# A change to a kernel

A Trainium2 kernel in Tile. Each change is traced through the code before it is run; then its result is given, and at the end why.

## The inputs

From the reference program:

~~~python
D_MODEL = 1024
BATCH = 1
SEQ = 256
DEPTH = 1
N_MEM = 256
NORM_EPS = 1e-6
NEG_INF = -1e30
MIX_WIDTH = D_MODEL
MOBA_WIDTH = MIX_WIDTH // 2
RET_WIDTH = MIX_WIDTH - MOBA_WIDTH
MOBA_HEAD_DIM = 64
MOBA_HEADS = MOBA_WIDTH // MOBA_HEAD_DIM
MOBA_BLOCK = 256
MOBA_TOPK = 3
MOBA_Q_BLOCK = 32
ROPE_THETA = 500000.0
ROPE_DIM = MOBA_HEAD_DIM // 4
RET_HEADS = 4
RET_V_DIM = RET_WIDTH // RET_HEADS
RET_QK_DIM = RET_V_DIM // 2
RET_CHUNK = 128
RET_THETA = 10000.0
CROSS_HEADS = 4
CROSS_HEAD_DIM = D_MODEL // CROSS_HEADS
D_FF = -(-8 * D_MODEL // (3 * 256)) * 256
W_MQ = MOBA_WIDTH
W_MK = MOBA_WIDTH
W_MV = MOBA_WIDTH
W_RQ = RET_HEADS * RET_QK_DIM
W_RK = RET_HEADS * RET_QK_DIM
W_RV = RET_WIDTH
W_RG = RET_WIDTH
IN_PROJ_WIDTH = W_MQ + W_MK + W_MV + W_RQ + W_RK + W_RV + W_RG
DEPTH_2 = 2
Q_BLOCK = 128
D_FF_2 = 4 * D_MODEL
N_EVEN = (DEPTH_2 + 1) // 2
N_ODD = DEPTH_2 // 2
A_HEADS = 8
A_HEAD_DIM = 64
A_WIDTH = A_HEADS * A_HEAD_DIM
A_ROT_DIM = A_HEAD_DIM // 4
def setup_inputs(seed=0):
    out = dict(first_inputs(seed))
    for name, value in second_inputs(seed + 1).items():
        if name != "x":
            out[name + "_2"] = value
    return out
def setup_inputs(seed=0):
    import zlib
    import numpy as np
    out = dict(_drawn_inputs(seed))
    spreads = {}
    factors = {'norm_mix_pre_2': 2.751,
     'norm_mix_post_2': 4.777,
     'norm_ffn_pre_2': 4.437,
     'norm_ffn_post_2': 4.962,
     'odd_q_norm_2': 8.0,
     'odd_kv_norm_2': 6.608}
    for name, (base, spread) in spreads.items():
        noise = np.random.default_rng([zlib.crc32(name.encode()), seed]).standard_normal(out[name].shape)
        drawn = base * np.exp(spread * noise) if base else spread * noise
        out[name] = __import__('jax').numpy.asarray(drawn.astype(out[name].dtype))
    for name, factor in factors.items():
        out[name] = (out[name] * factor).astype(out[name].dtype)
    return out
~~~

## The kernel

This version passes the check below. Parts that the changes do not touch are left out, as marked.

~~~python
import math
from contextlib import ExitStack
import numpy as np
import concourse.bass as bass
import concourse.tile as tile
from concourse import mybir
F32 = mybir.dt.float32
F32R = mybir.dt.float32r
BF = mybir.dt.bfloat16
I32 = mybir.dt.int32
AF = mybir.ActivationFunctionType
ALU = mybir.AluOpType
AX = mybir.AxisListType
PSUM = bass.MemoryType.PSUM
P = 128
S = 256
NB = S // P
DM = 1024
EPS = 1e-6
NEG = -1e30
GONE = -3e38
THETA = 500000.0
F_SWI = 2816
F_MLP = 4096
CHAIN = 6
_C = {}
# ... lines 27 to 31 left out
N_CONST = _n
def constants():
    c = np.zeros((P, N_CONST), np.float32)
    def put(name, a):
        lo, hi = _C[name]
        c[:, lo:hi] = np.asarray(a, np.float32).reshape(-1, hi - lo)
# ... lines 38 to 49 left out
    def tables(inv):
        ang = (pos[:, None] * inv[None, :].astype(f)).astype(f)
        cc, ss = np.cos(ang), np.sin(ang)
        cc = np.concatenate([cc, cc], 1).reshape(NB, P, -1).transpose(1, 0, 2)
        ss = np.concatenate([-ss, ss], 1).reshape(NB, P, -1).transpose(1, 0, 2)
        return cc.reshape(P, -1), ss.reshape(P, -1)
# ... lines 56 to 64 left out
def _cols(*spans):
    return np.concatenate([np.arange(a, b) for a, b in spans])
def _wide(kts, widths, nk=2):
    out, c = [], 0
    for w in widths:
        out += [(k, min(nk, kts - k), c, c + w) for k in range(0, kts, nk)]
        c += w
    return out
def _down(kts, per_group, nk=2):
    return [(k, nk, c, c + 512) for g in range(0, kts, per_group) for c in (0, 512)
            for k in range(g, g + per_group, nk)]
_W5 = [512] * 8
WEIGHTS = {
# ... lines 78 to 99 left out
PRE = {
# ... lines 101 to 104 left out
COLS = {}
# ... lines 106 to 110 left out
N_COLS = _n
GAINS = {
# ... lines 113 to 116 left out
def pack(w, cols, blocks):
    if cols is not None:
        w = w[:, cols]
    parts = []
    for k, nk, a, b in blocks:
        t = w[k * P:(k + nk) * P, a:b].reshape(nk, P, b - a).transpose(1, 0, 2)
        parts.append(t.ravel())
    return np.ascontiguousarray(np.concatenate(parts))
class Group:
    def __init__(self, kern, name, n, pool=None, bufs=None):
        self.kern, self.name, self.n, self.pool, self.bufs = kern, name, n, pool, bufs
        self.got = []
    def __getitem__(self, i):
        while len(self.got) <= i:
            self.got.append(self.kern.wblock(self.name, self.pool, self.bufs))
        return self.got[i]
class Later:
    def __init__(self):
        self.hi = self.lo = self.r = None
class Kern:
    def __init__(self, tc, ins, out, ctx, debug=None):
        self.tc, self.nc, self.ins, self.out, self.ctx = tc, tc.nc, ins, out, ctx
        self.debug = debug
        pool = lambda n, b, **k: ctx.enter_context(tc.tile_pool(name=n, bufs=b, **k))
# ... lines 141 to 151 left out
        self.due = []
    def after(self, n, fn):
        d = [n, fn]
        self.due.append(d)
        return d
    def tick(self):
        for d in self.due:
            d[0] -= 1
        while True:
            ready = [d for d in self.due if d[0] <= 0]
            if not ready:
                return
            self.due.remove(ready[0])
            ready[0][1]()
    def flush(self):
        while self.due:
            self.due.pop(0)[1]()
    def need(self, handles):
        for d in handles:
            if any(d is x for x in self.due):
                self.due = [x for x in self.due if x is not d]
                d[1]()
    @staticmethod
    def take(gen, n=1):
        for _ in range(n):
            if next(gen, gen) is gen:
                return False
        return True
    @staticmethod
    def run_all(gen):
        for _ in gen:
            pass
    def wblock(self, name, pool=None, bufs=None):
        nc = self.nc
        k, nk, a, b = WEIGHTS[name][3][self.widx[name]]
# ... lines 187 to 190 left out
        src = self.ins["W_" + name]
        raw = self.wraw.tile([P, nk * n], F32, name="wraw", tag="wraw")
        nc.sync.dma_start(raw, bass.AP(tensor=src.tensor, offset=src.offset + off, ap=[[nk * n, P], [1, nk * n]]))
        pool = pool or self.whl
        hi = pool.tile([P, nk * n], F32R, name="whi", tag="whi", bufs=bufs)
        lo = pool.tile([P, nk * n], F32R, name="wlo", tag="wlo", bufs=bufs)
# ... lines 197 to 200 left out
    def gain(self, name, n=DM):
        inp, layer = GAINS[name]
        g = self.ins[inp]
        t = self.gpool.tile([P, n], F32, name="gain", tag="gain")
        self.nc.sync.dma_start(t, bass.AP(tensor=g.tensor, offset=g.offset + layer * n, ap=[[0, P], [1, n]]))
        return t
    def col(self, name):
        a, b = COLS[name]
        return self.gcols[:, a:b]
    def c(self, name):
        a, b = _C[name]
        return self.consts[:, a:b]
    def st(self, n=1):
        return self.small.tile([P, n], F32, name="st", tag=f"st{n}", bufs=16 if n == 1 else 6)
    def rsqrt(self, ms, n=1):
        r = self.st(n)
        self.nc.gpsimd.tensor_tensor(r, ms, self.mhalf[:, :n], op=ALU.pow)
        return r
    def times(self, r, by):
        t = self.st()
        self.nc.vector.tensor_scalar(t, r, by, None, op0=ALU.mult)
        return t
    def mean_sq(self, parts, n, scale=None):
        nc = self.nc
        sums = []
        sc = float(n) ** -0.5
        if scale is not None:
            sc = self.times(scale, sc)
        for x in parts:
            junk = self.scr.tile([P, 512], BF, name="junk", tag="junk", bufs=2)
            s = self.st()
            nc.scalar.activation(junk[:, :x.shape[1]], x, AF.Square, scale=sc, accum_out=s)
            sums.append(s)
        e = self.st()
        if len(sums) == 2:
            nc.vector.scalar_tensor_tensor(e, sums[0], EPS, sums[1], op0=ALU.add, op1=ALU.add)
        else:
            nc.vector.tensor_scalar(e, sums[0], EPS, None, op0=ALU.add)
        return self.rsqrt(e)
    def tp(self):
        return self.psum.tile([P, 4, P], F32, name="tp", tag="tp", bufs=2)
    def split(self, hi, lo, src, a, m, g=None):
        nc = self.nc
        tp = self.tp()
        for j in range(m):
            nc.tensor.transpose(tp[:, j, :], src(j), self.ident)
        s = slice(a, a + m)
        t = tp[:, :m, :]
        if g is not None:
            t = self.scr.tile([P, 4, P], F32, name="xg", tag="xg", bufs=4)[:, :m, :]
            nc.vector.tensor_mul(t, tp[:, :m, :], g[:, :, None].to_broadcast([P, m, P]))
        nc.scalar.activation(hi[:, s, :], t, AF.Copy)
        nc.vector.tensor_sub(lo[:, s, :], t, hi[:, s, :].bitcast(F32))
    def parts(self, n, name="h", pool=None, bufs=2):
        h = Later()
        pool = pool or self.act
        h.hi = pool.tile([P, n, P], F32R, name=name + "hi", tag=name + "hi", bufs=bufs)
        h.lo = pool.tile([P, n, P], F32R, name=name + "lo", tag=name + "lo", bufs=bufs)
        h.wait = []
        return h
    def split_later(self, h, delay, src, a, m, g=None):
        h.wait.append(self.after(delay, lambda: self.split(h.hi, h.lo, src, a, m, g)))
    def pre(self, x, g, delay=0, pool=None, name="h"):
        h = self.parts(8, name, pool)
        for i in range(2):
            self.split_later(h, delay + i, lambda j, i=i: x[:, (4 * i + j) * P:(4 * i + j + 1) * P], 4 * i, 4, g[:, 4 * i:4 * i + 4])
        h.r = self.mean_sq([x[:, :512], x[:, 512:]], DM)
        return h
    def mm3(self, ps, pairs, start=True, stop=True):
        nc = self.nc
        n = len(pairs)
        for i, (ah, al, bh, bl) in enumerate(pairs):
            nc.tensor.matmul(ps, ah, bh, start=start and i == 0, stop=False)
            nc.tensor.matmul(ps, ah, bl, start=False, stop=False)
            nc.tensor.matmul(ps, al, bh, start=False, stop=stop and i == n - 1)
    @staticmethod
    def pairs(h, block, base=0):
        k, nk, hi, lo = block
        return [(h.hi[:, k - base + j, :], h.lo[:, k - base + j, :], hi[:, j, :], lo[:, j, :]) for j in range(nk)]
    def proj(self, h, grp, done, tag="mm"):
        ps = None
        for i in range(grp.n):
            b = grp[i]
            if ps is None:
                self.need(h.wait)
                w = b[2].shape[2]
                ps = self.psum.tile([P, 512], F32, name=tag, tag=tag, bufs={"mm": 2, "acc": 4}[tag])[:, :w]
            pairs = self.pairs(h, b)
            for n, p in enumerate(pairs):
                last = i == grp.n - 1 and n == len(pairs) - 1
                self.mm3(ps, [p], start=i == 0 and n == 0, stop=last)
                if last:
                    done(ps)
                self.tick()
                yield
    def both(self, h, name, n, done):
        grp = Group(self, name, n)
        for b in range(NB):
            yield from self.proj(h[b], grp, lambda ps, b=b: done(b, ps))
    def scaled(self, out, ps, r):
        self.nc.scalar.activation(out, ps, AF.Copy, scale=r)
    def rope(self, t, heads, off, rd, cc, ss):
        nc = self.nc
        hf = rd // 2
        v = t[:, :, off:off + rd]
        ta = self.ph.tile([P, 512], F32, name="ra", tag="ra", bufs=1)[:, :heads * rd].rearrange("p (h d) -> p h d", h=heads)
        tb = self.ph.tile([P, 512], F32, name="rb", tag="rb", bufs=1)[:, :heads * rd].rearrange("p (h d) -> p h d", h=heads)
        bc = lambda a, w: a[:, None, :].to_broadcast([P, heads, w])
        nc.vector.tensor_mul(ta, v, bc(cc, rd))
        nc.vector.tensor_mul(tb[:, :, :hf], v[:, :, hf:], bc(ss[:, :hf], hf))
        nc.vector.tensor_mul(tb[:, :, hf:], v[:, :, :hf], bc(ss[:, hf:], hf))
        nc.vector.tensor_add(v, ta, tb)
    def copy(self, eng, out, src):
        if eng == "s":
            self.nc.scalar.activation(out, src, AF.Copy)
        else:
            self.nc.vector.tensor_copy(out, src)
    def trans(self, out, src, n, eng="s"):
        tp = self.tp()
        w = src(0).shape[1]
        for j in range(n):
            self.nc.tensor.transpose(tp[:w, j, :], src(j), self.ident)
        self.copy(eng, out, tp[:w, :n, :])
    def post(self, b, halves, g):
        nc = self.nc
        mg = []
        for i, ps in enumerate(halves):
            t = self.scr.tile([P, 512], F32, name="xg", tag="xg", bufs=4)
            nc.vector.tensor_mul(t, ps, g[:, 512 * i:512 * (i + 1)])
            mg.append(t)
        r = self.mean_sq(halves, DM)
        for i in range(2):
            s = slice(512 * i, 512 * (i + 1))
            nc.vector.scalar_tensor_tensor(self.x[b][:, s], mg[i], r, self.x[b][:, s], op0=ALU.mult, op1=ALU.add)
    def close(self, b, halves, g_post, g_next, nxt):
        self.post(b, halves, g_post)
        self.dbg(b)
        if g_next is None:
            o = self.out
            for i in range(2):
                self.nc.sync.dma_start(bass.AP(tensor=o.tensor, offset=o.offset + b * P * DM + 512 * i, ap=[[DM, P], [1, 512]]),
                                       self.x[b][:, 512 * i:512 * i + 512])
        else:
            nxt[b] = self.pre(self.x[b], g_next, CHAIN)
    def dbg(self, b):
        if self.debug is not None:
            d, i = self.debug
            i[b] += 1
            self.nc.sync.dma_start(d[i[b] - 1, b * P:(b + 1) * P, :], self.x[b])
    def out_proj(self, name, hT, g_post, g_next, nxt):
        grps = [Group(self, name, 4) for _ in range(2)]
        def one(b):
            ps = []
            for i in range(2):
                yield from self.proj(hT[b], grps[i], ps.append, "acc")
            self.close(b, ps, g_post, g_next, nxt)
        return [one(b) for b in range(NB)]
    @staticmethod
    def units(n_heads, nk, rows):
        per = 512 // nk
        step = 2 if rows else 1
        return [[h0 + i + step * j for j in range(per)] for h0 in range(0, n_heads, per * step) for i in range(step)]
    def attend(self, jobs):
        nc = self.nc
        n = len(jobs)
        live = {}
        def scores(u):
            j = jobs[u]
            nk, heads = j["nk"], j["heads"]
            nu, per, scale = 512 // nk, 512 // j["dv"], j.get("scale", 1.0)
            sp = self.psum.tile([P, nu, nk], F32, name="s", tag="acc", bufs=4)
            pr = self.ph.tile([P, nu, nk], F32, name="pr", tag="pr", bufs=3)
            mx = self.st(nu)
            for i, h in enumerate(heads):
                qs, ks = j["q"](h), j["k"](h)
                for p in range(len(qs)):
                    nc.tensor.matmul(sp[:, i, :], qs[p], ks[p], start=p == 0, stop=p == len(qs) - 1)
            if j["bias"] is None:
                nc.vector.tensor_reduce(mx, sp, op=ALU.max, axis=AX.X, negate=True)
                if scale != 1.0:
                    nc.vector.tensor_scalar(mx, mx, scale, None, op0=ALU.mult)
            rs = j["sums"]
            for i, h in enumerate(heads):
                r, m = rs(h), mx[:, i:i + 1]
                if j["bias"] is None:
                    nc.scalar.activation(pr[:, i, :], sp[:, i, :], AF.Exp, bias=m, scale=scale, accum_out=r)
                else:
                    sm = self.ph.tile([P, S], F32, name="sm", tag="sm", bufs=2)[:, :nk]
                    nc.vector.tensor_tensor_reduce(sm, sp[:, i, :], j["bias"], scale=-1.0, scalar=3e38, op0=ALU.add,
                                                   op1=ALU.min, accum_out=m)
                    nc.scalar.activation(pr[:, i, :], sm, AF.Exp, bias=m, scale=-1.0, accum_out=r)
            live[u] = pr
        def turn(u):
            j = jobs[u]
            nck = j["nk"] // P
            pr = live[u]
            pt = self.ph.tile([P, 4, P], F32, name="pt", tag="pt", bufs=2)
            self.trans(pt, lambda i: pr[:, i // nck, (i % nck) * P:(i % nck + 1) * P], 4, j["eng"])
            live[u] = pt
        def values(u):
            j = jobs[u]
            nck, dv, pt = j["nk"] // P, j["dv"], live.pop(u)
            for i, h in enumerate(j["heads"]):
                op, c0 = j["bank"](h)
                for c in range(nck):
                    nc.tensor.matmul(op[:, c0:c0 + dv], pt[:, i * nck + c, :], j["v"](h, c), start=c == 0, stop=c == nck - 1)
                j["end"](h)
        for t in range(n + 2):
            if t < n:
                scores(t)
                yield
            if t >= 2:
                values(t - 2)
                yield
            if 1 <= t <= n:
                turn(t - 1)
                yield
    def jobs(self, n_heads, nk, q, k, v, dv, bias, o, done, scale=1.0, rows=False, eng="s"):
        nc = self.nc
        per = 512 // dv
        banks, left = {}, {}
        def bank(h):
            i = h // per
            if "op" not in banks.setdefault(i, {}):
                banks[i]["op"] = self.psum.tile([P, 512], F32, name="o", tag="mm", bufs=2)
            return banks[i]["op"], (h % per) * dv
        def sums(h):
            i = h // per
            if "rs" not in banks.setdefault(i, {}):
                banks[i]["rs"] = self.st(per)
            return banks[i]["rs"][:, h % per:h % per + 1]
        def end(h):
            i = h // per
            left[i] = left.get(i, per) - 1
            if left[i]:
                return
            ri = self.st(per)
            nc.vector.reciprocal(ri, banks[i]["rs"])
            nc.vector.tensor_mul(o[:, i * 512:(i + 1) * 512].rearrange("p (h d) -> p h d", d=dv),
                                 banks[i]["op"].rearrange("p (h d) -> p h d", d=dv),
                                 ri[:, :, None].to_broadcast([P, per, dv]))
            done(i)
        return [dict(nk=nk, heads=hs, q=q, k=k, v=v, dv=dv, bias=bias, scale=scale, bank=bank, sums=sums, end=end,
                     eng=eng[u % len(eng)]) for u, hs in enumerate(self.units(n_heads, nk, rows))]
    def mingle(self, main, fill, k):
        for i, _ in enumerate(main):
            self.take(fill, k(i) if callable(k) else k)
    def run(self):
        nc, ins = self.nc, self.ins
        self.ident = self.const.tile([P, P], F32, name="ident")
        nc.sync.dma_start(self.ident, ins["ident"])
        self.gcols = self.const.tile([P, N_COLS], F32, name="gcols")
        self.mhalf = self.const.tile([P, 8], F32, name="mhalf")
# ... lines 454 to 462 left out
    def tables(self):
        nc = self.nc
        n = NB * 24
        pi = self.const.tile([P, NB], I32, name="posi")
        p = self.ins["positions_2"]
        nc.sync.dma_start(pi, bass.AP(tensor=p.tensor, offset=p.offset, ap=[[1, P], [P, NB]]))
        pf = self.const.tile([P, NB], F32, name="posf")
        nc.vector.tensor_copy(pf, pi)
        self.cc = self.const.tile([P, NB, 48], F32, name="cc")
        self.ss = self.const.tile([P, NB, 48], F32, name="ss")
        with self.tc.tile_pool(name="ang", bufs=1) as ap:
            ang = ap.tile([P, n], F32, name="ang")
            for b in range(NB):
                nc.vector.tensor_scalar(ang[:, 24 * b:24 * b + 24], self.c("inv"), pf[:, b:b + 1], None, op0=ALU.mult)
            kk = ap.tile([P, n], F32, name="kk")
# ... lines 478 to 491 left out
            sn = ap.tile([P, NB, 24], F32, name="sn")
            cs = ap.tile([P, NB, 24], F32, name="cs")
            ab = ap.tile([P, n], F32, name="ab")
            hp = ap.tile([P, 1], F32, name="hp")
# ... lines 496 to 504 left out
    def memory(self):
        nc, tc, ins = self.nc, self.tc, self.ins
        bl = range(NB)
        self.mem_ctx = ExitStack()
        mp = self.mem_ctx.enter_context(tc.tile_pool(name="memkv", bufs=1))
        self.mkT = mp.tile([P, NB, 8, P], F32, name="mkT")
        self.mv = [mp.tile([P, DM], F32, name=f"mv{b}") for b in bl]
        with tc.tile_pool(name="mem", bufs=2) as wp:
            self.ph = wp
            hm = []
            for b in bl:
                t = wp.tile([P, DM], F32, name="mem", tag="mem")
# ... lines 517 to 523 left out
            def keys(i):
                def done(b, ps):
                    t = wp.tile([P, 512], F32, name="mk", tag="mk")
                    self.scaled(t, ps, hm[b].r)
                    self.after(4, lambda: self.trans(self.mkT[:, b, 4 * i:4 * i + 4, :], lambda j: t[:, j * P:(j + 1) * P], 4))
                return done
            def vals(i):
                return lambda b, ps: self.scaled(self.mv[b][:, 512 * i:512 * i + 512], ps, hm[b].r)
            self.run_all(self.both(hm, "w_ckv", 4, keys(0)))
            for b in bl:
                t = self.res.tile([P, DM], F32, name=f"x{b}", tag=f"x{b}")
                nc.sync.dma_start(t, ins["x"][0, b * P:(b + 1) * P, :])
                self.x.append(t)
            self.consts = self.const.tile([P, N_CONST], F32, name="consts")
# ... lines 538 to 545 left out
    def mixer1(self, h):
        nc, tc = self.nc, self.tc
        bl = range(NB)
        nxt = [None, None]
        with tc.tile_pool(name="mix1", bufs=1) as wp:
            self.ph = wp
            T = lambda shape, name, **k: wp.tile(shape, F32, name=name, tag=name, **k)
# ... lines 553 to 561 left out
            q8 = []
            def gate(b, ps):
                nc.scalar.activation(mix[b][:, 512:], ps, AF.Silu, scale=h[b].r)
                q8.append(self.times(h[b].r, 0.125))
            def ret_qk(b, ps):
                t = T([P, 512], "qk", bufs=2)
                self.scaled(t, ps, h[b].r)
# ... lines 569 to 574 left out
                else:
                    nc.vector.tensor_mul(d.rearrange("p (h d) -> p h d", d=64), t3[:, :4], bc("qdec"))
                def turn():
                    self.trans(rqT[b], lambda j: t[:, j * P:(j + 1) * P], 2)
                    self.trans(rkT[b], lambda j: t[:, 256 + j * P:256 + (j + 1) * P], 2)
                    if b:
                        self.trans(rqdT, lambda j: d[:, j * P:(j + 1) * P], 2)
                self.after(6, turn)
            def ret_v(b, ps):
                self.scaled(rv[b], ps, h[b].r)
                if b:
                    self.after(2, state_of)
                self.after(3, lambda: inner(b))
            state = T([P, 2, 2, P], "state")
            def state_of():
                sp = self.psum.tile([P, 2, 2, P], F32, name="state", tag="acc", bufs=4)
                nc.vector.memset(state, 0.0)
                for j in range(2):
                    nc.tensor.matmul(sp[:, j].rearrange("p i v -> p (i v)"), rkd[:, P * j:P * j + P],
                                     rv[0][:, 2 * P * j:2 * P * (j + 1)], start=True, stop=True)
                for i in range(2):
                    s = slice(64 * i, 64 * i + 64)
                    nc.vector.tensor_copy(state[s, :, i, :], sp[s, :, i, :])
            def inner(b):
                at = [self.psum.tile([P, 2, P], F32, name="at", tag="acc", bufs=4) for _ in range(2)]
                for hd in range(4):
                    s = slice(64 * (hd % 2), 64 * (hd % 2) + 64)
                    nc.tensor.matmul(at[hd % 2][:, hd // 2, :], rkT[b][s, hd // 2, :], rqT[b][s, hd // 2, :], start=True, stop=True)
                am = T([P, 4, P], "am", bufs=2)
                dec = self.c("decay").rearrange("p (h i) -> p h i", h=4)
                for i in range(2):
                    nc.vector.tensor_mul(am[:, i::2, :], at[i], dec[:, i::2, :])
                self.after(3, lambda: outer(b, am))
            def outer(b, am):
                ro = self.psum.tile([P, 4, P], F32, name="ro", tag="acc", bufs=4)
                for hd in range(4):
                    if b:
                        nc.tensor.matmul(ro[:, hd, :], rqdT[:, hd // 2, :], state[:, hd // 2, hd % 2, :], start=True, stop=False)
                    nc.tensor.matmul(ro[:, hd, :], am[:, hd, :], rv[b][:, P * hd:P * hd + P], start=not b, stop=True)
                sq = T([P, 4, P], "am", bufs=2)
                nc.scalar.activation(sq, ro, AF.Square, scale=P ** -0.5)
                ms = self.st(4)
                nc.vector.tensor_reduce(ms, sq, op=ALU.add, axis=AX.X)
# ... lines 618 to 622 left out
                nc.vector.tensor_mul(mix[b][:, 512:], mix[b][:, 512:], m.rearrange("p h d -> p (h d)"))
            def moba_qk(which):
                def done(b, ps):
                    t = T([P, 512], "qk", bufs=2)
                    self.scaled(t, ps, (h[b].r, q8[b])[which])
                    self.rope(t.rearrange("p (h d) -> p h d", d=64), 8, 0, 16,
                              self.c("mcc")[:, 16 * b:16 * b + 16], self.c("mss")[:, 16 * b:16 * b + 16])
                    self.after(4, lambda: self.trans((kT[:, b], qT[b])[which], lambda j: t[:, j * P:(j + 1) * P], 4))
                return done
            self.run_all(self.both(h, "w_in", 4, gate))
            self.run_all(self.both(h, "w_in", 4, ret_qk))
            self.run_all(self.both(h, "w_in", 4, ret_v))
            self.run_all(self.both(h, "w_in", 4, moba_qk(0)))
            self.run_all(self.both(h, "w_in", 4, moba_qk(1)))
            mv = self.both(h, "w_in", 4, lambda b, ps: self.scaled(vv[b], ps, h[b].r))
            self.take(mv, 8)
            hT = {}
            gp, gn = self.gain("g_post_mix"), self.col("g_pre_cross")
            def turned(b):
                def done(i):
                    hT[b] = self.parts(8)
                    self.split_later(hT[b], 0, lambda j: mix[b][:, 512 + j * P:512 + (j + 1) * P], 4, 4)
                    self.split_later(hT[b], 3, lambda j: mix[b][:, j * P:(j + 1) * P], 0, 4)
                return done
            jobs = []
            rows = lambda hd: slice(64 * (hd % 2), 64 * (hd % 2) + 64)
            for b in bl:
                nk = P * (b + 1)
                jobs += self.jobs(8, nk, lambda hd, b=b: [qT[b][rows(hd), hd // 2, :]],
                                  lambda hd, b=b: [kT[rows(hd), 0:b + 1, hd // 2, :]],
                                  lambda hd, c: vv[c][:, 64 * hd:64 * hd + 64], 64,
                                  self.c("cmask")[:, S - nk:], mix[b][:, :512], turned(b), rows=True)
            out = self.out_proj("w_out", hT, gp, gn, nxt)
            self.weave(self.attend(jobs), [mv, out[0]], 1, lambda g: g is mv or 0 in hT)
            self.run_all(mv)
            self.run_all(out[0])
            self.run_all(out[1])
        return nxt
    def weave(self, main, fills, k, ready):
        fills = list(fills)
        for _ in main:
            self.tick()
            n = k
            while n and fills and ready(fills[0]):
                if self.take(fills[0]):
                    n -= 1
                else:
                    fills.pop(0)
    def cross(self, h):
        tc = self.tc
        bl = range(NB)
        nxt = [None, None]
        with tc.tile_pool(name="cross", bufs=1) as wp:
            self.ph = wp
            T = lambda shape, name, **k: wp.tile(shape, F32, name=name, tag=name, **k)
            qT = [T([P, 8, P], f"cqT{b}") for b in bl]
            def quer(i):
                def done(b, ps):
                    t = T([P, 512], "cq", bufs=3)
                    self.scaled(t, ps, h[b].r)
                    self.after(3, lambda: self.trans(qT[b][:, 4 * i:4 * i + 4, :], lambda j: t[:, j * P:(j + 1) * P], 4))
                return done
            self.run_all(self.both(h, "w_cq", 4, quer(0)))
            last = self.both(h, "w_cq", 4, quer(1))
            self.take(last, 8)
            hT = {}
            gp, gn = self.gain("g_post_cross"), self.col("g_pre_ffn")
            def turned(b, o):
                def done(i):
                    if b not in hT:
                        hT[b] = self.parts(8)
                    self.split_later(hT[b], 2, lambda j: o[:, 512 * i + j * P:512 * i + (j + 1) * P], 4 * i, 4)
                return done
            jobs = []
            for b in bl:
                o = T([P, DM], "co", bufs=2)
                jobs += self.jobs(4, S, lambda hd, b=b: [qT[b][:, 2 * hd + j, :] for j in range(2)],
                                  lambda hd: [self.mkT[:, :, 2 * hd + j, :] for j in range(2)],
                                  lambda hd, c: self.mv[c][:, 256 * hd:256 * hd + 256], 256, None, o, turned(b, o),
                                  scale=1.0 / 16)
            out = self.out_proj("w_co", hT, gp, gn, nxt)
            self.weave(self.attend(jobs), [last, out[0]], 2, lambda g: g is last or (0 in hT and len(hT[0].wait) == 2))
            self.run_all(last)
            self.run_all(out[0])
            self.run_all(out[1])
        self.mem_ctx.close()
        return nxt
    def feed(self, *a):
        with self.tc.tile_pool(name="feed", bufs=2) as self.ph:
            return self.feed_in(*a)
    def feed_in(self, h, name_up, name_down, n_groups, hidden, kts, g_post, g_next):
        bl = range(NB)
        nxt = [None, None]
        acc = {}
        tail = 4 // kts
        gp = self.gain(g_post)
        gn = self.col(g_next) if g_next else None
        f = {}
        def up(g):
            grp = Group(self, name_up, 4)
            for b in bl:
                def done(ps, b=b):
                    t = hidden(b, ps, h[b].r)
                    f[g, b] = self.parts(kts, "f", self.ph, 4)
                    f[g, b].src = lambda j: t[:, j * P:(j + 1) * P]
                self.run_all(self.proj(h[b], grp, done))
        def turn(g, b):
            self.split(f[g, b].hi, f[g, b].lo, f[g, b].src, 0, kts)
        def down(g, b, w):
            for i in range(2):
                if g == 0:
                    acc[b, i] = self.psum.tile([P, 512], F32, name="acc", tag="acc", bufs=4)
                for n in range(kts // 2):
                    bk = w[i][n]
                    self.mm3(acc[b, i], self.pairs(f[g, b], bk, g * kts), start=g == 0 and n == 0,
                             stop=g == n_groups - 1 and n == kts // 2 - 1)
                    self.tick()
                    self.tick()
            if g == n_groups - 1:
                self.close(b, [acc[b, 0], acc[b, 1]], gp, gn, nxt)
        def down_w():
            return [Group(self, name_down, kts // 2, self.ph, 5) for _ in range(2)]
        for g in range(n_groups):
            up(g)
            turn(g, 0)
            if g and g - 1 < n_groups - tail:
                w = down_w()
                down(g - 1, 0, w)
                turn(g, 1)
                down(g - 1, 1, w)
            else:
                turn(g, 1)
        ws = [down_w() for _ in range(tail)]
        for b in bl:
            for n in range(tail):
                down(n_groups - tail + n, b, ws[n])
        return nxt
    def swiglu(self, h):
        nc = self.nc
        def hidden(b, ps, r):
            t = self.ph.tile([P, 512], F32, name="hid", tag="hid")
            u = self.ph.tile([P, 512], F32, name="hid2", tag="hid2")
            nc.scalar.activation(t[:, :256], ps[:, :256], AF.Silu, scale=r)
            nc.vector.scalar_tensor_tensor(u[:, :256], ps[:, 256:], r, t[:, :256], op0=ALU.mult, op1=ALU.mult)
            return u
        return self.feed(h, "w_gate_up", "w_down", 11, hidden, 2, "g_post_ffn", "mix_pre0")
    def mlp(self, h, layer, g_next):
        nc = self.nc
        def hidden(b, ps, r):
            t = self.ph.tile([P, 512], F32, name="hid", tag="hid")
            u = self.ph.tile([P, 512], F32, name="hid2", tag="hid2")
            nc.scalar.activation(t, ps, AF.Relu, scale=r)
            nc.vector.tensor_mul(u, t, t)
            return u
        return self.feed(h, f"mlp1_{layer}", f"mlp2_{layer}", 8, hidden, 4, f"ffn_post{layer}", g_next)
    def mixer2(self, h):
        nc, tc = self.nc, self.tc
        bl = range(NB)
        nxt = [None, None]
        cc, ss = self.cc, self.ss
        with tc.tile_pool(name="mix2", bufs=1) as wp:
            self.ph = wp
            T = lambda shape, name, **k: wp.tile(shape, F32, name=name, tag=name, **k)
            kxT = T([P, NB, P], "kxT")
            wx = [T([P, 16], f"wx{b}") for b in bl]
            cw = T([P, 4, 3], "cw")
# ... lines 789 to 791 left out
            q8 = []
            def first(b, ps):
                t = T([P, 2, 64], "kx", bufs=2)
                for i in range(2):
                    self.scaled(t[:, i, :], ps[:, :64], h[b].r)
                self.rope(t, 2, 0, 16, cc[:, b, :16], ss[:, b, :16])
                self.after(4, lambda: self.trans(kxT[:, b:b + 1, :], lambda j: t.rearrange("p i d -> p (i d)"), 1))
                self.scaled(wx[b], ps[:, 64:80], self.times(h[b].r, 1.0 / 32))
                self.scaled(gc[b][:, :384], ps[:, 80:], h[b].r)
                q8.append(self.times(h[b].r, 0.125))
            qxT = [T([P, 8, P], f"qxT{b}") for b in bl]
            qT = [T([P, 4, P], f"qT{b}") for b in bl]
            kT = T([P, NB, 4, P], "kT")
            vv = [T([P, 512], f"vv{b}") for b in bl]
            def roped(out, r):
                def done(b, ps):
                    t = T([P, 512], "qk", bufs=2)
                    self.scaled(t, ps, r(b))
                    self.rope(t.rearrange("p (h d) -> p h d", d=64), 8, 0, 16, cc[:, b, :16], ss[:, b, :16])
                    self.after(4, lambda: self.trans(out(b), lambda j: t[:, j * P:(j + 1) * P], 4))
                return done
            one = lambda b: h[b].r
            self.run_all(self.both(h, "e_in", 4, first))
            for i in range(2):
                self.run_all(self.both(h, "e_in", 4, roped(lambda b, i=i: qxT[b][:, 4 * i:4 * i + 4, :], one)))
            score = [T([P, P * (b + 1)], f"sc{b}") for b in bl]
            def index():
                for b in bl:
                    nk = P * (b + 1)
                    nu = 512 // nk
                    start = True
                    for heads in self.units(16, nk, True):
                        sp = self.psum.tile([P, nu, nk], F32, name="sx", tag="acc", bufs=4)
                        for i, hd in enumerate(heads):
                            s = slice(64 * (hd % 2), 64 * (hd % 2) + 64)
                            nc.tensor.matmul(sp[:, i, :], qxT[b][s, hd // 2, :], kxT[s, :b + 1, :], start=True, stop=True)
                        rel = T([P, 512], "rel", bufs=2).rearrange("p (i k) -> p i k", i=nu)
                        nc.scalar.activation(rel, sp, AF.Relu)
                        for i, hd in enumerate(heads):
                            prev = self.c("cmask")[:, S - nk:] if start else score[b]
                            start = False
                            nc.vector.scalar_tensor_tensor(score[b], rel[:, i, :], wx[b][:, hd:hd + 1], prev,
                                                           op0=ALU.mult, op1=ALU.add)
                        yield
                    for _ in range(8):
                        m8 = self.st(8)
                        nc.vector.max(m8, score[b])
                        nc.vector.match_replace(score[b], in_to_replace=m8, in_values=score[b], imm_value=GONE)
                    nc.vector.tensor_scalar(score[b], score[b], -2e38, NEG, op0=ALU.is_gt, op1=ALU.mult)
                    nc.vector.tensor_add(score[b], score[b], self.c("cmask")[:, S - nk:])
            def qkv():
                yield from self.both(h, "e_in", 4, roped(lambda b: qT[b], lambda b: q8[b]))
                yield from self.both(h, "e_in", 4, roped(lambda b: kT[:, b], one))
                yield from self.both(h, "e_in", 4, lambda b, ps: self.scaled(vv[b], ps, h[b].r))
            fill = qkv()
            self.take(fill, 8)
# ... lines 848 to 853 left out
            def conv1(b, ps):
                self.scaled(gc[b][:, 384:], ps[:, :128], h[b].r)
                nc.vector.scalar_tensor_tensor(gc[b][:, :256], ps[:, 128:], h[b].r, gc[b][:, :256], op0=ALU.mult, op1=ALU.mult)
            def conv2(b, ps):
                nc.vector.scalar_tensor_tensor(gc[b][:, 256:], ps[:, :256], h[b].r, gc[b][:, 256:], op0=ALU.mult, op1=ALU.mult)
                self.scaled(gb[b][:, :128], ps[:, 256:], h[b].r)
                y = ys[b] = T([P, 4, P], f"y{b}")
                def turn():
                    a = b * P
                    self.trans(uT[:, :, 2 + a:2 + a + P], lambda j: gc[b][:, j * P:(j + 1) * P], 4)
                    for j in range(4):
                        nc.vector.tensor_scalar(y[:, j, :], uT[:, j, a:a + P], cw[:, j, 0:1], None, op0=ALU.mult)
                        for i in (1, 2):
                            nc.vector.scalar_tensor_tensor(y[:, j, :], uT[:, j, a + i:a + i + P], cw[:, j, i:i + 1],
                                                           y[:, j, :], op0=ALU.mult, op1=ALU.add)
                self.after(3, turn)
            def conv3(b, ps):
                self.scaled(gb[b][:, 128:], ps, h[b].r)
                def turn():
                    y = ys[b]
                    tp = self.tp()
                    for j in range(4):
                        nc.tensor.transpose(tp[:, j, :], gb[b][:, j * P:(j + 1) * P], self.ident)
                    nc.vector.tensor_mul(y, y, tp)
                ready[b] = self.after(3, turn)
            ys, ready = {}, {}
            def conv():
                yield from self.both(h, "e_in", 4, conv1)
                yield from self.both(h, "e_in", 4, conv2)
                yield from self.both(h, "e_in", 4, conv3)
            def turned(b):
                def done(i):
                    def conv_part():
                        self.need([ready[b]])
                        hi, lo, s = hT[b].hi, hT[b].lo, slice(4, 8)
                        nc.scalar.activation(hi[:, s, :], ys[b], AF.Copy)
                        nc.vector.tensor_sub(lo[:, s, :], ys[b], hi[:, s, :].bitcast(F32))
                    def start():
                        hT[b] = self.parts(8)
                        self.split_later(hT[b], 3, lambda j: mix[b][:, j * P:(j + 1) * P], 0, 4)
                        hT[b].wait.append(self.after(3, conv_part))
                    begun[b] = start
                return done
# ... lines 897 to 911 left out
            out = self.out_proj("e_out", hT, gp, gn, nxt)
            self.run_all(out[0])
            self.run_all(out[1])
        return nxt
    def mla(self, h):
        nc, tc = self.nc, self.tc
        bl = range(NB)
        nxt = [None, None]
        with tc.tile_pool(name="mla", bufs=1) as wp:
            self.ph = wp
            T = lambda shape, name, **k: wp.tile(shape, F32, name=name, tag=name, **k)
            low = {}
            kr = [T([P, 1, 32], f"kr{b}") for b in bl]
            def down(name, w):
                g = self.col({"dkv": "kv_norm", "dq": "q_norm"}[name])
                def done(b, ps):
                    r = h[b].r
                    t = T([P, 384], "low", bufs=2)
                    nc.scalar.activation(t[:, :w], ps[:, :w], AF.Copy)
                    m = w // P
                    hh = low[name, b] = self.parts(m, "l" + name, wp)
                    self.split_later(hh, 3, lambda j: t[:, j * P:(j + 1) * P], 0, m, g)
                    rn = self.mean_sq([ps[:, :w]], w, scale=r)
                    hh.r = self.st()
                    if name == "dq":
                        nc.vector.tensor_scalar(hh.r, rn, r, 96.0 ** -0.5, op0=ALU.mult, op1=ALU.mult)
                    else:
                        nc.vector.tensor_scalar(hh.r, rn, r, None, op0=ALU.mult)
                        self.scaled(kr[b][:, 0, :], ps[:, 256:288], r)
                        self.rope(kr[b], 1, 0, 32, self.cc[:, b, 16:], self.ss[:, b, 16:])
                return done
            self.run_all(self.both(h, "dkv", 4, down("dkv", 256)))
            self.run_all(self.both(h, "dq", 4, down("dq", 384)))
            kT = T([96, NB, 16, P], "kT")
            vv = [T([P, DM], f"vv{b}") for b in bl]
            qT = [T([96, 16, P], f"qT{b}") for b in bl]
            def up_kv(i):
                def done(b, ps):
                    r = low["dkv", b].r
                    ps = ps.rearrange("p (h d) -> p h d", d=128)
                    t = T([P, 4, 96], "kt", bufs=3)
                    self.scaled(t[:, :, :64], ps[:, :, :64], r)
                    nc.vector.tensor_copy(t[:, :, 64:], kr[b].to_broadcast([P, 4, 32]))
                    self.scaled(vv[b][:, 256 * i:256 * i + 256].rearrange("p (h d) -> p h d", d=64), ps[:, :, 64:], r)
                    self.after(2, lambda: self.trans(kT[:, b, 4 * i:4 * i + 4, :], lambda j: t[:, j, :], 4, "v"))
                return done
            def up_q(i, b):
                def done(ps):
                    t = T([P, 4, 96], "kt", bufs=3)
                    self.scaled(t, ps.rearrange("p (h d) -> p h d", d=96), low["dq", b].r)
                    self.rope(t, 4, 64, 32, self.cc[:, b, 16:], self.ss[:, b, 16:])
                    self.after(3, lambda: self.trans(qT[b][:, 4 * i:4 * i + 4, :], lambda j: t[:, j, :], 4, "v"))
                return done
            for i in range(4):
                self.run_all(self.both([low["dkv", b] for b in bl], "ukv", 1, up_kv(i)))
            uq = [Group(self, "uq", 2) for _ in range(4)]
            for i in range(4):
                self.run_all(self.proj(low["dq", 0], uq[i], up_q(i, 0)))
            def second():
                for i in range(4):
                    yield from self.proj(low["dq", 1], uq[i], up_q(i, 1))
            fill = second()
            hT = {}
            def turned(b, o):
                def done(i):
                    if b not in hT:
                        hT[b] = self.parts(8)
                    self.split_later(hT[b], 2, lambda j: o[:, 512 * i + j * P:512 * i + (j + 1) * P], 4 * i, 4)
                return done
# ... lines 981 to 988 left out
            out = self.out_proj("w_o", hT, gp, gn, nxt)
            self.weave(self.attend(jobs), [fill, out[0]], 1, lambda g: g is fill or (0 in hT and len(hT[0].wait) == 2))
            self.run_all(out[0])
            self.run_all(out[1])
# ... lines 993 to 995 left out
    for name, (src, layer, cols, blocks) in WEIGHTS.items():
# ... lines 997 to 999 left out
    for src, _ in GAINS.values():
# ... lines 1001 to 1006 left out
def body(tc, ins, out, debug=None):
    with ExitStack() as ctx:
        k = Kern(tc, ins, out, ctx, debug)
        with tc.manual_schedule(engines={mybir.EngineType.PE}):
            k.run()
def kernel(**inputs):
# ... lines 1013 to 1016 left out
    for name, a in arrays_of(inputs).items():
        arrays[f"in_{name}_dram"] = a
        ins[name] = nc.dram_tensor(f"in_{name}_dram", a.shape, mybir.dt.from_np(a.dtype), kind="ExternalInput").ap()
    out = nc.dram_tensor("out_0_dram", (1, S, DM), F32, kind="ExternalOutput").ap()
# ... lines 1021 to 1025 left out
~~~

## The check

Each version is built for the chip and then run in the instruction-level simulator with its race detector on. The run must end, and the outputs must be finite and agree with the reference within bounds. A version can fail by a data race, a semaphore race, a deadlock, NaN or inf, wrong values, a read of memory that it has not written, or a refusal by the build. The simulator fills memory that was never written with NaN and refuses most reads of bytes that still belong to an earlier tile. Tile gives a tile its slot at its first write; tiles of one tag take their slots in the order in which the code first writes them, while other ready work may be reordered; a deadlock over slots is found when the kernel is built.

## Change 1, to the kernel above

~~~diff
--- before.py
+++ after.py
@@ -264,7 +264,9 @@
         h = self.parts(8, name, pool)
         for i in range(2):
             self.split_later(h, delay + i, lambda j, i=i: x[:, (4 * i + j) * P:(4 * i + j + 1) * P], 4 * i, 4, g[:, 4 * i:4 * i + 4])
-        h.r = self.mean_sq([x[:, :512], x[:, 512:]], DM)
+        def scale():
+            h.r = self.mean_sq([x[:, :512], x[:, 512:]], DM)
+        h.wait.append(self.after(delay + 1, scale))
         return h
     def mm3(self, ps, pairs, start=True, stop=True):
         nc = self.nc
@@ -297,6 +299,11 @@
         grp = Group(self, name, n)
         for b in range(NB):
             yield from self.proj(h[b], grp, lambda ps, b=b: done(b, ps))
+    def lead(self, h, *groups):
+        groups = [(Group(self, name, n), done) for name, n, done in groups]
+        for b in range(NB):
+            for grp, done in groups:
+                yield from self.proj(h[b], grp, lambda ps, b=b, done=done: done(b, ps))
     def scaled(self, out, ps, r):
         self.nc.scalar.activation(out, ps, AF.Copy, scale=r)
     def rope(self, t, heads, off, rd, cc, ss):
@@ -629,8 +636,7 @@
                               self.c("mcc")[:, 16 * b:16 * b + 16], self.c("mss")[:, 16 * b:16 * b + 16])
                     self.after(4, lambda: self.trans((kT[:, b], qT[b])[which], lambda j: t[:, j * P:(j + 1) * P], 4))
                 return done
-            self.run_all(self.both(h, "w_in", 4, gate))
-            self.run_all(self.both(h, "w_in", 4, ret_qk))
+            self.run_all(self.lead(h, ("w_in", 4, gate), ("w_in", 4, ret_qk)))
             self.run_all(self.both(h, "w_in", 4, ret_v))
             self.run_all(self.both(h, "w_in", 4, moba_qk(0)))
             self.run_all(self.both(h, "w_in", 4, moba_qk(1)))
@@ -682,9 +688,8 @@
                     self.scaled(t, ps, h[b].r)
                     self.after(3, lambda: self.trans(qT[b][:, 4 * i:4 * i + 4, :], lambda j: t[:, j * P:(j + 1) * P], 4))
                 return done
-            self.run_all(self.both(h, "w_cq", 4, quer(0)))
-            last = self.both(h, "w_cq", 4, quer(1))
-            self.take(last, 8)
+            last = self.lead(h, ("w_cq", 4, quer(0)), ("w_cq", 4, quer(1)))
+            self.take(last, 20)
             hT = {}
             gp, gn = self.gain("g_post_cross"), self.col("g_pre_ffn")
             def turned(b, o):
@@ -718,14 +723,17 @@
         gp = self.gain(g_post)
         gn = self.col(g_next) if g_next else None
         f = {}
-        def up(g):
-            grp = Group(self, name_up, 4)
+        def up(gs):
+            grps = {g: Group(self, name_up, 4) for g in gs}
             for b in bl:
-                def done(ps, b=b):
-                    t = hidden(b, ps, h[b].r)
-                    f[g, b] = self.parts(kts, "f", self.ph, 4)
-                    f[g, b].src = lambda j: t[:, j * P:(j + 1) * P]
-                self.run_all(self.proj(h[b], grp, done))
+                for g in gs:
+                    def done(ps, b=b, g=g):
+                        t = hidden(b, ps, h[b].r)
+                        f[g, b] = self.parts(kts, "f", self.ph, 4)
+                        f[g, b].src = lambda j: t[:, j * P:(j + 1) * P]
+                        if g < 2:
+                            self.after(6, lambda: turn(g, b))
+                    self.run_all(self.proj(h[b], grps[g], done))
         def turn(g, b):
             self.split(f[g, b].hi, f[g, b].lo, f[g, b].src, 0, kts)
         def down(g, b, w):
@@ -742,15 +750,22 @@
                 self.close(b, [acc[b, 0], acc[b, 1]], gp, gn, nxt)
         def down_w():
             return [Group(self, name_down, kts // 2, self.ph, 5) for _ in range(2)]
-        for g in range(n_groups):
-            up(g)
-            turn(g, 0)
-            if g and g - 1 < n_groups - tail:
+        up([0, 1])
+        for g in range(2, n_groups + 1):
+            if g < n_groups:
+                up([g])
+                turn(g, 0)
+            if g - 1 < n_groups - tail:
                 w = down_w()
+                if g == 2:
+                    for b in bl:
+                        down(0, b, w)
+                    w = down_w()
                 down(g - 1, 0, w)
-                turn(g, 1)
+                if g < n_groups:
+                    turn(g, 1)
                 down(g - 1, 1, w)
-            else:
+            elif g < n_groups:
                 turn(g, 1)
         ws = [down_w() for _ in range(tail)]
         for b in bl:
@@ -811,9 +826,9 @@
                     self.after(4, lambda: self.trans(out(b), lambda j: t[:, j * P:(j + 1) * P], 4))
                 return done
             one = lambda b: h[b].r
-            self.run_all(self.both(h, "e_in", 4, first))
-            for i in range(2):
-                self.run_all(self.both(h, "e_in", 4, roped(lambda b, i=i: qxT[b][:, 4 * i:4 * i + 4, :], one)))
+            quer = [roped(lambda b, i=i: qxT[b][:, 4 * i:4 * i + 4, :], one) for i in range(2)]
+            self.run_all(self.lead(h, ("e_in", 4, first), ("e_in", 4, quer[0])))
+            self.run_all(self.both(h, "e_in", 4, quer[1]))
             score = [T([P, P * (b + 1)], f"sc{b}") for b in bl]
             def index():
                 for b in bl:
@@ -940,8 +955,7 @@
                         self.scaled(kr[b][:, 0, :], ps[:, 256:288], r)
                         self.rope(kr[b], 1, 0, 32, self.cc[:, b, 16:], self.ss[:, b, 16:])
                 return done
-            self.run_all(self.both(h, "dkv", 4, down("dkv", 256)))
-            self.run_all(self.both(h, "dq", 4, down("dq", 384)))
+            self.run_all(self.lead(h, ("dkv", 4, down("dkv", 256)), ("dq", 4, down("dq", 384))))
             kT = T([96, NB, 16, P], "kT")
             vv = [T([P, DM], f"vv{b}") for b in bl]
             qT = [T([96, 16, P], f"qT{b}") for b in bl]
~~~

### Trace

1. The diff, in order.
 - `pre`: the call to `mean_sq` moves into `scale`, queued at `delay + 1` on `h.wait`. It touches `x`, tag `st1` and `junk`.
 - `lead`: new generator, block order b outer, group inner, so two groups of weight blocks stay live (tag `whi`/`wlo` in `whl`).
 - `mixer1`: gate and `ret_qk` go through `lead`.
 - `cross`: both `w_cq` halves go through one `lead`; `take(last, 20)` replaces one full pass plus `take(last, 8)`. It touches `qT[b]`, tags `cq`, `mm`, `tp`.
 - `feed_in`: groups 0 and 1 go up together, their turns are queued with delay 6, and `down(0, ...)` moves to the trip g=2. It touches tags `fhi`/`flo` (4 slots), `hid2`, and `whi` (5 slots).
 - `mixer2`: `first` and `quer[0]` through `lead`.
 - `mla`: `dkv` and `dq` through `lead`.

2. Deferred `h.r`. Could a reader meet `None`? The printed readers sit in `done` callbacks, which `proj` calls after `self.need(h.wait)`; `need` runs anything still due, including `scale`. `x[b]` is next rewritten in `post`, after those projections. Callers inside the left-out part of `memory` are not judged. The printed uses close.

3. Live weight blocks under `lead`. Two groups of 4 make 8 blocks, reused for b=1. `out_proj` already holds `grps` of 4 + 4 from `whl` across `one(0)` and `one(1)`, with the same demand, so the slot count of `whl`, although left out, must cover 8. `widx` advances gate first, then `ret_qk`, the same sequence as before, because b=0 fetches every block.

4. `mixer1`. `ret_qk(0)` ends at step 16 and its `turn` (delay 6) fires during gate b=1. `ret_qk(1)` ends at step 32 and its turn fires on the sixth tick, inside `ret_v` b=0. `inner(0)` is queued later, after `rkT[0]` exists. `q8` is appended in order b=0, b=1. This closes on the printed lines.

5. `cross`, step counts. `w_cq` has 4 blocks over 8 k-tiles (`self.parts(8)`), so 8 pairs and 8 yields for each `proj`; the old `take(last, 8)` finished exactly one of them. The new sequence is: b0 half 0 steps 1–8, b0 half 1 steps 9–16, b1 half 0 steps 17–24, b1 half 1 steps 25–32. `take(last, 20)` stops at step 20. `quer(1)(0)` ran in step 16 with `after(3, ...)`; ticks 16, 17, 18 bring it to 0, so `qT[0]` is complete before attention.

6. Is `qT[1]` complete before its scores? `units(4, 256, False)` gives heads [0,1] and [2,3], so jobs 0 and 1 are b=0, job 2 is b=1 heads 0,1, and job 3 is b=1 heads 2,3. Queries are `qT[b][:, 2 * hd + j, :]`: job 2 reads columns 0–3 (half 0), job 3 reads columns 4–7 (half 1). `weave` does one `self.tick()` then two fill steps after each yield of `attend`:
 - yield 1, `scores(0)`: steps 21, 22.
 - yield 2, `scores(1)`: steps 23, 24. Step 24 calls `quer(0)(1)`, queues delay 3, and its own tick leaves 2.
 - yield 3, `turn(0)`: weave tick leaves 1; step 25 ticks to 0 and writes `qT[1][:, 0:4]`. Then step 26.
 - yield 4, `scores(2)`: reads columns 0–3, which are already written. Steps 27, 28.
 - yield 5, `values(0)`: steps 29, 30.
 - yield 6, `turn(1)`: weave tick, then steps 31, 32. Step 32 calls `quer(1)(1)`, queues `self.after(3, lambda: self.trans(qT[b][:, 4 * i:4 * i + 4, :], ...))`, and its tick leaves 2.
 - The next advance of `attend` runs `scores(3)` at t=3 at once.
 Nothing between step 32 and `scores(3)` ticks, and `scores` contains no `need`. Its matmuls on `qT[1][:, 4..7, :]` are therefore emitted while the only writer of those columns still sits in `self.due`.

7. Could dependency tracking rescue that read? Tile orders accesses from the history seen so far; a writer emitted later becomes a write after the read. PE follows program order under `manual_schedule`, so the transposes for that half come after `scores(3)` on PE as well. The old order had step 16 of `quer(1)` after yield 4, so the ticks following it fired the transpose before yield 7. The new count removes that margin. Columns 4–7 of tag `cqT1` (one slot, pool `cross`) have no writer before this read; the bytes are either another pool's remains, such as `mix1`'s, or never written. Finding: a read of unwritten memory, on every schedule.

8. PSUM `mm` in the same stretch. b1 half 0 is open from step 17 and closes at step 24, before `values(0)` asks for `o`. b1 half 1 and `o` then take the two slots. The fill evacuates through `scaled` independently of `o`. No cycle appears here.

9. `feed_in`. Turns (0,0), (1,0), (0,1), (1,1) fill the four `fhi` slots; (1,1) fires on the sixth tick, inside `up([2])`. Then `turn(2, 0)` wants a fifth slot before `down(0, 0)` is emitted. Is that a cycle? PE transposes (2,0) into a `tp` bank and moves on to `down(0, 0)`, which needs only `f[0,0]`, weights and `acc`. Only the ACT copy and DVE subtraction wait, and other ready work may pass them. `down(0, 0)` then frees the slot. Down weights for `mlp` are 4 blocks in 5 slots, and the next 4 wait for the release after `down(0, 1)`. Trips run to g=7 for `mlp` (down of 6, tail 7) and g=9 for `swiglu` (down of 8, tail 9 and 10). No cycle is evident.

10. `mixer2` and `mla`. `q8` order holds. `low` (2 slots) is released by a delay-3 split inside the next 8-tick projection; `ldkv` and `ldq` have two tiles each. These close.

11. Weighing. The certain fault is step 6: `scores(3)` in `cross` precedes the write of `qT[1][:, 4:8]`. The fifth `fhi` tile is only a remote chance of a build deadlock. NaN would be the milder face of the same read, but the check refuses or flags reading those bytes first. The forecast is a read of memory not written for that tile.

Verdict before the run: it reads memory that it has not written, or goes out of bounds (chance of passing: 4 in 100).

### Result

The version read memory that it had not written, or went out of bounds.

~~~text
RuntimeError: Attempt to read data for sbuf tensor cqT1_1639 (id: 336) accessed memory that's potentially conflicting with
  - kT_606 (line 559, 
~~~

## Trying a fix

Step 6 already holds this fault. `cqT1_1639` is `qT[1]` in `cross`, read by `scores(3)`. `kT_606`, line 559, comes from the `T` lambda of `mixer1`; its remains lie in the bytes. The cut message gives no further entries. `self.take(last, 20)` must leave ticks for the final transpose.

~~~diff
--- before.py
+++ after.py
@@ -690,5 +690,5 @@
                 return done
             last = self.lead(h, ("w_cq", 4, quer(0)), ("w_cq", 4, quer(1)))
-            self.take(last, 20)
+            self.take(last, 24)
             hT = {}
             gp, gn = self.gain("g_post_cross"), self.col("g_pre_ffn")
~~~

With 24 steps taken, `quer(1)(1)` runs at step 32 after yield 4. Its own tick leaves 2, and the ticks after yields 5 and 6 emit the transpose before `scores(3)`. The half-0 transpose fires at step 25, before `scores(2)`. Order and slot demand in attention return to those of the passing version. The remaining risk is a hidden fault in the `fhi` slots of `feed_in` or in left-out lines, both of which look remote. Chance of passing: 88 in 100.

The patched version passed the check.

The run confirms that the order now satisfies the check; it was not run on a chip. The patch cures the fault. It gives up part of the overlap: 8 fill steps remain for attention instead of 12. Not quite true is "Order and slot demand in attention return to those of the passing version": `qT[1][:, 0:4]`, formerly transposed before attention, is now transposed after `scores(0)`.

## Why change 1 failed

The deciding rule comes from the code: a callback left in `self.due` has emitted nothing, and `scores` calls neither `self.tick()` nor `self.need`. Before the change, `self.take(last, 8)` left 8 steps of the last projection, so it ended after the fourth yield and two further weave ticks came before `scores(3)`.

A chip would be harmed too (not run): the program itself places the matmuls before the transposes, and the Trainium skill's TensorE page says matmuls start and complete in program order, so they multiply stale bytes.

The trace in hindsight. The forecast of the trace was right. Step 6 decided it, and its counts hold on recount.

One false step, 9: "Trips run to g=7 for `mlp` (down of 6, tail 7) and g=9 for `swiglu`". `range(2, n_groups + 1)` runs to g=8 and g=11; only the down calls inside the loop end at 7 and 9, and `swiglu` still goes up at g=10. The same step is also wrong that "the next 4 wait for the release after `down(0, 1)`": four blocks leave one of the five slots free, so the first of the next four need not wait, and each block is released after its own last use inside `down(0, 1)`.

Step 3 inferred the unprinted slot count of `whl` from `out_proj`, and step 2 left the callers in the unprinted part of `memory` unjudged. The patched version keeps `lead`, the deferred `scale` and the new feed order and passes, which settles the doubts of steps 2, 3 and 9 for the check.

To carry over. When projections are reordered around an interleaved consumer, count at which yield each delayed callback is emitted and compare it with the first read of every slice it writes; here the delay of 3 was only sufficient while the last projection ended two yields earlier.
